# A change to a kernel

A Trainium2 kernel in raw Bass. Each change is traced through the code before it is run; then its result is given, and at the end why.

## The inputs

From the reference program:

~~~python
D_MODEL = 1024
BATCH = 1
SEQ = 512
DEPTH = 2
GRID_W = 64
CTX_LEN = 256
ROPE_THETA = 10000.0
RMS_EPS = 1e-6
GLA_HEADS = 4
GLA_DK = 64
GLA_DV = 128
GLA_RANK = 16
GLA_TAU = 16.0
GLA_CHUNK = 64
SWA_HEADS = 8
SWA_KV_HEADS = 2
SWA_HD = 64
WINDOW = 128
SWA_BLOCK = WINDOW
MLA_HEADS = 8
MLA_Q_RANK = 512
MLA_KV_RANK = 256
MLA_NOPE = 128
MLA_ROPE = 64
MLA_V = 128
MLA_BLOCK = 128
MLA_SCALE = (MLA_NOPE + MLA_ROPE) ** -0.5
N_EXPERTS = 64
TOP_K = 8
N_GROUPS = 8
TOPK_GROUPS = 4
D_EXPERT = 256
D_SHARED = 256
ROUTED_SCALE = 2.5
MOE_BLOCK = 128
EVEN_SPLITS = (GLA_HEADS * GLA_DK, GLA_HEADS * GLA_DK, GLA_HEADS * GLA_DV, GLA_HEADS * GLA_DV, GLA_RANK, GLA_RANK, SWA_HEADS * SWA_HD, SWA_KV_HEADS * SWA_HD, SWA_KV_HEADS * SWA_HD)
EVEN_IN = sum(EVEN_SPLITS)
EVEN_OUT = GLA_HEADS * GLA_DV + SWA_HEADS * SWA_HD
ODD_SPLITS = (MLA_Q_RANK, MLA_KV_RANK, MLA_ROPE)
ODD_IN = sum(ODD_SPLITS)
ODD_OUT = MLA_HEADS * MLA_V
N_EVEN = (DEPTH + 1) // 2
N_ODD = DEPTH // 2
~~~

The reference program's inputs, by name, type and shape:

~~~text
x: float32 [1, 512, 1024]
c: float32 [1, 1024]
ctx: float32 [1, 256, 1024]
c_ctx: float32 [1024]
w_mod: float32 [2, 1024, 6144]
b_mod: float32 [2, 6144]
g_mix_pre: float32 [2, 1024]
g_mix_post: float32 [2, 1024]
g_ffn_pre: float32 [2, 1024]
g_ffn_post: float32 [2, 1024]
w_in_e: float32 [1, 1024, 2336]
gla_wa2: float32 [1, 2, 16, 256]
gla_ba: float32 [1, 2, 256]
gla_norm: float32 [1, 128]
swa_sink: float32 [1, 8]
w_out_e: float32 [1, 1024, 1024]
w_in_o: float32 [1, 1024, 832]
mla_q_norm: float32 [1, 512]
mla_kv_norm: float32 [1, 256]
w_uq: float32 [1, 512, 1536]
w_ukv: float32 [1, 256, 2048]
w_out_o: float32 [1, 1024, 1024]
w_router: float32 [2, 1024, 64]
b_router: float32 [2, 64]
w_exp_gate: float32 [2, 64, 1024, 256]
w_exp_up: float32 [2, 64, 1024, 256]
w_exp_down: float32 [2, 64, 256, 1024]
w_sh_gate: float32 [2, 1024, 256]
w_sh_up: float32 [2, 1024, 256]
w_sh_down: float32 [2, 256, 1024]
~~~

## The kernel

This version passes the check below. Parts that the changes do not touch are left out, as marked.

~~~python
from contextlib import ExitStack
import numpy as np
import concourse.bass as bass
from concourse import mybir
F32 = mybir.dt.float32
I32 = mybir.dt.int32
ALU = mybir.AluOpType
ACT = mybir.ActivationFunctionType
AX = mybir.AxisListType.X
P = 128
D = 1024
KD = D // P
NCTX, NLAT = 256, 512
T = NCTX + NLAT
NT = T // P
CT = NCTX // P
# ... lines 17 to 19 left out
SH, SKV, SHD, WIN = 8, 2, 64, 128
# ... lines 21 to 39 left out
EXPERT_W = 2 * KD * DE + 2 * D
QUADS = 4
LOADED = 4
# ... lines 43 to 47 left out
class Phase:
# ... lines 49 to 58 left out
    def sb(self, name, shape, dt=F32):
        return self.stack.enter_context(self.nc.sbuf_tensor(self.tag + name, shape, dt))
    def ps(self, name, shape, dt=F32):
        return self.stack.enter_context(self.nc.psum_tensor(self.tag + name, shape, dt))
# ... lines 63 to 88 left out
def start(tr):
    nc, dr = tr.nc, tr.dram
    N = 2 * D // 512
    with Phase(nc) as ph:
# ... lines 93 to 103 left out
        with ph.block() as block:
            @block.sync
            def _(sp):
# ... lines 107 to 114 left out
                sp.dma_start(tr.ident[:], dr["c_ident"]).then_inc(h_loaded, 16)
# ... lines 116 to 121 left out
            def _(act):
# ... lines 123 to 132 left out
                nc.scalar.activation(rt[:], tr.h_ss[:], ACT.Sqrt, bias=tr.eps[:, 0:1], scale=1.0 / D).then_inc(rooted, 1)
# ... lines 134 to 166 left out
        self.tr, self.nc = tr, tr.nc
# ... lines 168 to 206 left out
def norm_transpose(tr, layer, uT, load_ahead):
    nc = tr.nc
    with Phase(nc) as ph:
        xn = [ph.sb(f"xn{i}", [P, D]) for i in range(2)]
        pt = [ph.ps(f"pt{i}", [P, 4, P]) for i in range(4)]
        scaled, turned, placed = ph.sem("scaled"), ph.sem("turned"), ph.sem("placed")
        placed_v = ph.sem("placed_v")
        with ph.block() as block:
# ... lines 215 to 218 left out
            def _(act):
                for t in range(NT):
                    s = 1 if t < CT else 0
                    act.wait_ge(turned, 2 * t + 2)
                    for k in range(4, 8):
                        nc.scalar.activation(uT[:, k, t * P:(t + 1) * P], pt[(2 * t + 1) % 4][:, k - 4, :],
                                             ACT.Identity, bias=tr.pre_shift[:, layer, k, s:s + 1],
                                             scale=tr.pre_scale[:, layer, k, s:s + 1]).then_inc(placed, 1)
            @block.vector
            def _(dve):
                def scale(t):
                    if t >= 2:
                        dve.wait_ge(turned, 2 * (t - 1))
                    nc.vector.tensor_scalar(xn[t % 2][:], tr.h[:, t, :], tr.h_rs[:, t:t + 1], None, ALU.mult) \
                        .then_inc(scaled, 1)
# ... lines 234 to 244 left out
            def _(pe):
                for t in range(NT):
                    pe.wait_ge(scaled, t + 1)
                    for half in range(2):
                        if t >= 2:
                            pe.wait_ge(placed if half else placed_v, 4 * (t - 1))
# ... lines 251 to 270 left out
def even_project(tr, uT, qkT, aT, sqT, skT, v, gs, sv, spare, decays, w, w_loaded):
# ... lines 272 to 285 left out
    MC, MBUF, ABUF = 256, 5, 4
    slices = [(0, n) for n in range(2 * D // MC, 6 * D // MC)] + [(1, n) for n in range(6 * D // MC)]
    items = [(i, s) for i, (layer, n) in enumerate(slices) for s in range(1 if layer and n >= 2 * D // MC else 2)]
# ... lines 289 to 294 left out
    with Phase(nc) as ph:
# ... lines 296 to 319 left out
        with ph.block() as block:
            @block.sync
            def _(sp):
# ... lines 323 to 327 left out
                for q in range(ROWS):
                    sp.wait_ge(stored[q], 16 * sum(m // 2 % ROWS == q for m in range(len(items))))
# ... lines 330 to 412 left out
ORDER = [list(range(NT)), list(range(CT))[::-1] + list(range(CT, NT))[::-1]]
# ... lines 414 to 481 left out
def gla_outputs(tr, spare, qa, qb, kb, v, sm, gs, cat):
    nc, dr = tr.nc, tr.dram
    with Phase(nc) as ph:
# ... lines 485 to 499 left out
        with ph.block() as block:
# ... lines 501 to 506 left out
            def _(pe):
# ... lines 508 to 516 left out
                def from_states(c):
                    if c >= 2:
                        pe.wait_ge(out_read, c - 1)
                    own = [d for d in range(2) if c != ORDER[d][0]]
                    for j in range(2):
                        for d in own:
                            x = 2 * d + j
                            mm = nc.tensor.matmul(op[c % 2][0][:, 2 * j:2 * j + 2, :], qa[:, x, c * P:(c + 1) * P],
                                                  sm[:, c, x, :, :], start=(d == own[0]), stop=(d == own[-1]))
# ... lines 526 to 582 left out
            def _(act):
# ... lines 584 to 588 left out
                nc.scalar.activation(rt[:], ss[:], ACT.Sqrt, bias=tr.eps[:, 0:1], scale=1.0 / GDV).then_inc(rooted, 1)
# ... lines 590 to 596 left out
def local_attention(tr, sqT, skT, sv, cat, qkT, aT, qa, kb, carry):
# ... lines 598 to 600 left out
    scale = float(SHD ** -0.5)
    rotating = [sqT[:, i, NCTX:T] for i in range(SH // 2)] + [skT[:, i, NCTX:T] for i in range(SKV)]
    def keys(t):
        if t < CT:
            return list(range(CT)), 0
        near = [j for j in (t - 1, t, t + 1) if CT <= j < NT]
        return list(range(CT)) + near, (1 if t == CT else 0)
    with Phase(nc) as ph:
        s = [ph.sb(f"s{i}", [P, SH, NK]) for i in range(2)]
        pT = ph.sb("pT", [P, CT + 3, SH, P])
# ... lines 611 to 622 left out
        reset = pT[:, CT + 2].rearrange("p h n -> p (h n)")[:, 0:T]
# ... lines 624 to 649 left out
        with ph.block() as block:
# ... lines 651 to 672 left out
            def _(pe):
                def score(t, head):
                    near = keys(t)[0][CT:]
# ... lines 676 to 681 left out
                    if t == CT and head == 0:
# ... lines 683 to 708 left out
                def turn_quad(n):
# ... lines 710 to 715 left out
                    for i in range(4):
                        mm = nc.tensor.transpose(turn[n % 2][:, i, :], s[t % 2][:, 4 * q + i, b * P:(b + 1) * P],
                                                 tr.ident[:])
# ... lines 719 to 731 left out
                def turn_back(t):
# ... lines 733 to 735 left out
                    for i in range(SH // SKV):
                        mm = nc.tensor.transpose(op[:, i, :, :].rearrange("p g e -> p (g e)"), oT[:, i, :], tr.ident[:])
# ... lines 738 to 755 left out
            def _(dve):
# ... lines 757 to 816 left out
                def decays_between(t, i):
                    if 1 <= t < CT + 1 and i in (2, 5):
# ... lines 819 to 828 left out
                def mask_scores(t, head):
                    nk = len(keys(t)[0]) * P
# ... lines 831 to 834 left out
                    nc.vector.tensor_tensor_reduce(s[t % 2][:, head, 0:nk], raw[n % 2][:, NCTX:NCTX + nk],
                                                   mask[:, keys(t)[1], 0:nk], 1.0, NEG, ALU.add, ALU.max,
                                                   top[:, t, head:head + 1]).then_inc(masked, 1)
                def maxima(t):
                    dve.wait_ge(masked, SH * (t + 1))
                    nc.vector.scalar_tensor_tensor(m[:, t, :], top[:, t, :], scale, sink[:], ALU.mult, ALU.max) \
# ... lines 841 to 883 left out
            def _(act):
                def exps(t):
                    nk = len(keys(t)[0]) * P
                    act.wait_ge(negated, t + 1)
                    for head in range(SH):
                        nc.scalar.activation(s[t % 2][:, head, 0:nk], s[t % 2][:, head, 0:nk], ACT.Exp,
                                             bias=nm[:, t, head:head + 1], scale=scale,
# ... lines 891 to 901 left out
                def log_decays():
                    for x in range(4):
                        act.wait_ge(absed, 2 * x + 2)
                        nc.scalar.activation(qa[:, x, :], qa[:, x, :], ACT.Exp, scale=-1.0).then_inc(exped, 1)
# ... lines 906 to 908 left out
                def factors(x):
                    act.wait_ge(relative, x + 2)
                    nc.scalar.activation(qa[:, x, :], kb[:, x, :], ACT.Exp, scale=1.0 / GTAU).then_inc(factor_q, 1)
                    act.wait_ge(factor_q, x + 1)
                    nc.scalar.activation(kb[:, x, :], kb[:, x, :], ACT.Exp, scale=-1.0 / GTAU).then_inc(factor_k, 1)
# ... lines 914 to 936 left out
                for d in range(2):
                    b = ORDER[d][0]
                    for lo, hi in ((0, b), (b + 1, NT)):
                        if lo < hi:
                            nc.scalar.activation(carry[:, d, lo:hi, :], carry[:, d, lo:hi, :], ACT.Exp, scale=1.0 / GTAU)
def even_mixer(tr, layer):
    nc = tr.nc
    with ExitStack() as st:
        def sb(name, shape):
            return st.enter_context(nc.sbuf_tensor(name, shape, F32))
        cat = sb("cat_e", [P, NT, D])
        with ExitStack() as st:
# ... lines 949 to 965 left out
            with ExitStack() as late:
# ... lines 967 to 973 left out
                mix_out(tr, layer, cat, tile_major(cat), list(range(NT)), w_out[:], out_loaded)
        feed_forward(tr, layer, cat, list(range(NT)))
def mod_vector(tr, layer, i, s):
    return tr.mod_row[layer, i, s:s + 1, :].to_broadcast([P, D])
def mix_out(tr, layer, cat, vT, tiles, w, w_loaded):
    nc = tr.nc
    n_t = len(tiles)
    kinds = [0, 1] if tiles[0] < CT else [0]
    with Phase(nc) as ph:
# ... lines 983 to 995 left out
        y_scaled, h_done, scaled, row_done = ph.sem("y_scaled"), ph.sem("h_done"), ph.sem("scaled"), ph.sem("row_done")
        row_stored = [ph.sem(f"row_stored{i}") for i in range(2)]
        v_turned, v_v, v_a = ph.sem("v_turned"), ph.sem("v_placed_v"), ph.sem("v_placed_a")
        with ph.block() as block:
            @block.sync
            def _(sp):
# ... lines 1002 to 1004 left out
                for n, t in enumerate(tiles):
# ... lines 1006 to 1010 left out
            def _(pe):
                def turn_cat(n):
                    for half in range(2):
                        if n:
                            pe.wait_ge(cat_a if half else cat_v, n)
                        for k in range(4):
                            mm = nc.tensor.transpose(cb[half][:, k, :], cat[:, tiles[n], half * 4 + k:D:KD], tr.ident[:])
                        mm.then_inc(cat_turned, 1)
                def turn_v(n):
                    pe.wait_ge(row_done, n + 1)
                    for half in range(2):
                        if n:
                            pe.wait_ge(v_a if half else v_v, n)
                        for k in range(4):
                            mm = nc.tensor.transpose(vb[half][:, k, :], row[n % 2][:, half * 4 + k:D:KD], tr.ident[:])
# ... lines 1026 to 1028 left out
                for n in range(n_t):
# ... lines 1030 to 1035 left out
                    for half in range(2):
                        for k in range(KD):
                            mm = nc.tensor.matmul(yb[n % 2][:, half * 512:(half + 1) * 512], cT[n % 2][:, k, :],
                                                  w[:, k, half * 512:(half + 1) * 512],
# ... lines 1040 to 1045 left out
            def _(act):
# ... lines 1047 to 1051 left out
                def root(n, which, src):
# ... lines 1053 to 1056 left out
                    nc.scalar.activation(rt[:, which, n:n + 1], ss[:, which, n:n + 1], ACT.Sqrt,
                                         bias=tr.eps[:, 0:1], scale=1.0 / D).then_inc(rooted, 1)
                def place_v(n):
                    act.wait_ge(v_turned, 2 * n + 2)
                    nc.scalar.copy(vT[:, tiles[n], 4:8, :], vb[1][:]).then_inc(v_a, 1)
                place_cat(0)
                for n, t in enumerate(tiles):
# ... lines 1064 to 1067 left out
                    act.wait_ge(h_done, n + 1)
# ... lines 1069 to 1073 left out
            def _(dve):
# ... lines 1075 to 1079 left out
                def place_v(n):
                    dve.wait_ge(v_turned, 2 * n + 1)
                    nc.vector.tensor_copy(vT[:, tiles[n], 0:4, :], vb[0][:]).then_inc(v_v, 1)
# ... lines 1083 to 1088 left out
                for n, t in enumerate(tiles):
                    s = 1 if t < CT else 0
# ... lines 1091 to 1098 left out
                    nc.vector.tensor_tensor(tr.h[:, t, :], tr.h[:, t, :], tmp[n % 2][:], ALU.add).then_inc(h_done, 1)
                    dve.wait_ge(h_done, n + 1)
                    invert(n, 1)
                    nc.vector.scalar_tensor_tensor(tmp[n % 2][:], tr.h[:, t, :], rs[:, 1, n:n + 1], mb[:, 1, s, :],
                                                   ALU.mult, ALU.mult).then_inc(scaled, 1)
# ... lines 1104 to 1107 left out
            def _(pool):
                pool.wait_ge(loaded, 16 * 3 * len(kinds))
                for n, t in enumerate(tiles):
                    s = 1 if t < CT else 0
                    pool.wait_ge(scaled, n + 1)
# ... lines 1113 to 1126 left out
def route(tr, layer, vT, picks, tiles, ring, xg, s_hT, s_sg, gu_landed, down_landed):
    nc, dr = tr.nc, tr.dram
    n_t = len(tiles)
    with Phase(nc) as ph:
        wr = ring[:, 0, 2048:2048 + KD * NE].rearrange("p (k e) -> p k e", k=KD)
        bias = ph.sb("bias", [P, NE])
        before, name = ph.sb("before", [P, P]), ph.sb("name", [P, NT, TOPK])
# ... lines 1134 to 1143 left out
        sel = ring[:, 0, 1024:1024 + n_t * NE].rearrange("p (n e) -> p n e", e=NE)
        chosen = ph.sb("chosen", [P, n_t + 1, NE])
        m8 = ring[:, 0, 512:512 + n_t * NG * 8].rearrange("p (n g x) -> p n g x", g=NG, x=8)
# ... lines 1147 to 1178 left out
        lT = ring[:, 0, 0:HALF * P].rearrange("p (n t) -> p n t", t=P)
        s_up = [ring[:, LOADED - 1, EXPERT_W - 512 * (i + 3):EXPERT_W - 512 * (i + 2)] for i in range(2)]
# ... lines 1181 to 1200 left out
        with ph.block() as block:
            @block.sync
            def _(sp):
# ... lines 1204 to 1213 left out
                for slot in range(LOADED - 1):
                    e = sp.value_load(tr.blocks[0:1, OWNERS_AT + slot:OWNERS_AT + slot + 1], min_val=0, max_val=NE - 1)
                    load_gate_up(sp, tr, layer, ring, gu_landed, e, slot)
                    load_down(sp, tr, layer, ring, down_landed, e, slot)
            @block.tensor
            def _(pe):
                pe.wait_ge(loaded, 32)
                for k in range(KD):
                    for hf in range(2):
                        lo = tiles[0] + hf * HALF
# ... lines 1224 to 1226 left out
                def shared_part(first, count):
                    for x in range(first, first + count):
# ... lines 1229 to 1235 left out
                        mm = shared_product(nc, s_gu[g % 3], ring, vT, tiles, parts[g], breadth, k)
# ... lines 1237 to 1240 left out
                for n in range(n_t):
                    side = slice((n // HALF) * NE, (n // HALF + 1) * NE)
                    mm = nc.tensor.transpose(lg[:, n // HALF, (n % HALF) * NE:(n % HALF + 1) * NE], lT[side, n % HALF, :], tr.ident[side, side])
# ... lines 1244 to 1259 left out
                if layer == 0:
                    for i in range(3):
                        mm = nc.tensor.matmul(owner[:, i, :], owners[:, i:i + 1], tr.ident[:], start=True, stop=True)
# ... lines 1263 to 1267 left out
                for n in range(n_t):
# ... lines 1269 to 1271 left out
                    for k in range(TOPK):
                        for hf in range(2):
                            half = slice(hf * P // 2, (hf + 1) * P // 2)
                            mm = nc.tensor.matmul(named[half, :], in_row[:, n % HOTS, k, half], in_block[:, n % HOTS, k, :],
# ... lines 1276 to 1282 left out
            def _(act):
                for i, x in enumerate(("w_sh_gate", "w_sh_up")):
                    d = ring[:, LOADED - 1, 0:2 * KD * DE].rearrange("p (i k n) -> p i k n", i=2, k=KD)[:, i]
# ... lines 1286 to 1308 left out
            def _(dve):
# ... lines 1310 to 1366 left out
                nc.vector.scalar_tensor_tensor(junk[0][:], subs[:], 1.0, tr.ident[:, 0:NE], ALU.mult, ALU.mult,
                                               accum_out=col["subs_col"][:])
                link(nc.vector.scalar_tensor_tensor(junk[1][:], order_key[:], 1.0, tr.ident[:, 0:NE], ALU.mult, ALU.mult,
# ... lines 1370 to 1416 left out
                nc.vector.tensor_scalar(kinds[:, 0, :], tr.ident[:, 0:NE], col["start_col"][:, 0:1], None, ALU.mult)
                nc.vector.tensor_scalar(kinds[:, 1, :], tr.ident[:, 0:NE], col["kind_col"][:, 0:1], None, ALU.mult) \
# ... lines 1419 to 1431 left out
                else:
# ... lines 1433 to 1447 left out
                    nc.vector.tensor_tensor(spread[:].rearrange("p (t x) -> p t x", x=9),
                                            set_row[:].unsqueeze(1).to_broadcast([P, SETS, 9]),
                                            tr.ident[:, 0:SETS].unsqueeze(2).to_broadcast([P, SETS, 9]), ALU.mult) \
# ... lines 1451 to 1502 left out
                for n, t in enumerate(tiles):
# ... lines 1504 to 1513 left out
                half = pair[:, 1:2]
                for at, m, a in ((PAIRS_AT, STEPS / 2, 0.0), (ROUNDS_AT, 1.0, 0.0), (LAST_ROUND_AT, 1.0, -1.0),
                                 (LAST_AT, float(STEPS), -1.0), (LAST_BUT_ONE_AT, float(STEPS), -2.0),
                                 (STORED_AT, 8.0 * STEPS, -16.0), (FREED_AT, 8.0 * STEPS, -8.0 * STEPS - 16.0)):
                    nc.vector.tensor_scalar(tr.blocks[0:1, at:at + 1], half, m, a, ALU.mult, ALU.add)
# ... lines 1519 to 1537 left out
def experts(tr, layer, cat, ring, xg, picks, tiles, s_hT, s_sg, gu_landed, down_landed):
# ... lines 1539 to 1542 left out
    steps = []
    for c, n in enumerate(PATTERN):
        steps += [(c, "whole"), (c, "split")] if n == 2 else [(c, "single")]
    n_t = len(tiles)
    BUFS, HELD = 12, 4
    vT = tile_major(cat)
# ... lines 1549 to 1557 stand in the diff
        junk = ph.sb("junk", [P, len(tiles), TOPK, NE])
        y_idx = [ph.sb(f"y_idx{i}", [P, 1], I32) for i in range(2)]
        idx = [ph.sb(f"idx{i}", [P, QUADS], I32) for i in range(2)]
        xT = [ph.sb(f"xT{i}", [P, KD, P]) for i in range(2)]
        sg, hid = [ph.sb(f"sg{i}", [P, DE]) for i in range(2)], [ph.sb(f"hid{i}", [P, DE]) for i in range(2)]
# ... lines 1563 to 1578 left out
        room = ring[:, 1:LOADED, :].rearrange("p s n -> p (s n)").rearrange("p (i n) -> p i n", n=D)
        got = [room[:, i, :] for i in range(BUFS)]
        fs, sq, h_sq = [room[:, BUFS + i, :] for i in range(2)], room[:, BUFS + 2, :], room[:, BUFS + 3, :]
        post = room[:, BUFS + 4:BUFS + 6, :]
        f = [xT[0][:].rearrange("p k n -> p (k n)"), xT[1][:].rearrange("p k n -> p (k n)"), xg[0][:], xg[1][:]]
        ss, rt, rs = ph.sb("ss", [P, n_t]), ph.sb("rt", [P, n_t]), ph.sb("rs", [P, n_t])
# ... lines 1585 to 1591 stand in the diff
        inverted, scaled, h_done, out_stored = ph.sem("inverted"), ph.sem("scaled"), ph.sem("h_done"), ph.sem("out_stored")
        s_done, s_lit, s_made = ph.sem("shared_done"), ph.sem("shared_lit"), ph.sem("shared_made")
        weights_ready, weighed, taken, s_y_done = (ph.sem(x) for x in ("weights_ready", "weighed", "taken", "s_y_done"))
        s_y_placed, shared_added = ph.sem("s_y_placed"), ph.sem("shared_added")
        def table(eng, at, low, high):
# ... lines 1597 to 1611 left out
        with ph.block() as block:
            @block.sync
            def _(sp):
                y = tr.rows_y.rearrange("(t p k) n -> t p k n", p=P, k=TOPK)
                sp.wait_ge(all_stored, 2)
                for j, (n, k) in enumerate(seq):
                    old = j - BUFS
                    if old in by_pe:
                        sp.wait_ge(taken, by_pe.index(old) + 1)
# ... lines 1621 to 1626 stand in the diff
                    if not first:
                        pool.wait_ge(gathered[q], i * 16 * QUADS)
                        pool.wait_ge(x_turned, g - 1)
                    nc.gpsimd.tensor_copy(idx[q][:], tr.slot_row[:, :, bass.ds(g, 1)].rearrange("p q g -> p (q g)")) \
                        .then_inc(copied, 1)
# ... lines 1632 to 1664 left out
                store(g, g + 1, 0)
                store(g + 1, g + 2, 1)
                before = table(pool, STORED_AT, 16, 16 * PAIRS)
                for q in range(2):
                    pool.wait_ge(stored[q], before + 16)
# ... lines 1670 to 1689 stand in the diff
                def gate_up_of(slot):
                    return ring[:, slot, 0:2 * KD * DE].rearrange("p (i k n) -> p i k n", i=2, k=KD)
                def down_of(slot):
                    return ring[:, slot, 2 * KD * DE:W].rearrange("p (k n) -> p k n", k=2)
                def gate_up_whole(q, g, slot, n):
# ... lines 1695 to 1700 left out
                def gate_up_split(q, g, slot, n, small):
# ... lines 1702 to 1706 left out
                    if small is not None:
                        wa = ring[:, bass.ds(small + slot, 1), 0:2 * KD * DE] \
                            .rearrange("p s (i k n) -> p (s i) k n", i=2, k=KD)
                    for k in range(KD):
                        first, last = k == 0, k == KD - 1
                        nc.tensor.matmul(gu[q][lower, :], xT[q][:, k, lower], wa[:, :, k, :], start=first, stop=last)
                        mm = nc.tensor.matmul(gu[q][upper, :], xT[q][:, k, upper], wb[:, :, k, :], start=first, stop=last)
# ... lines 1714 to 1720 left out
                def down_whole(q, g, slot, n, read):
                    wait_down(g, slot, n, read)
                    w = down_of(slot)
                    for half in range(2):
                        for k in range(2):
                            mm = nc.tensor.matmul(yb[half], hT[q][:, k, :], w[:, k, half * 512:(half + 1) * 512],
                                                  start=(k == 0), stop=(k == 1))
                    mm.then_inc(y_done, 1)
                def down_split(q, g, slot, n, small):
# ... lines 1730 to 1733 left out
                    if small is not None:
                        wa = ring[:, bass.ds(small + slot, 1), 2 * KD * DE:W].rearrange("p s (k n) -> p (s k) n", k=2)
                    for half in range(2):
                        cols = slice(half * 512, (half + 1) * 512)
                        for k in range(2):
                            nc.tensor.matmul(yb[half][lower, :], hT[q][:, k, lower], wa[:, k, cols],
                                             start=(k == 0), stop=(k == 1))
                            mm = nc.tensor.matmul(yb[half][upper, :], hT[q][:, k, upper], wb[:, k, cols],
                                                  start=(k == 0), stop=(k == 1))
                    mm.then_inc(y_done, 1)
                def turn_hidden(q, g):
                    pe.wait_ge(hid_ready, g + 1)
                    for k in range(2):
                        mm = nc.tensor.transpose(hb[:, k, :], hid[q][:, k:DE:2], tr.ident[:])
# ... lines 1748 to 1775 left out
                for x, g in enumerate(left):
                    for k in range(KD):
                        mm = shared_product(nc, s_gu[x], ring, vT, tiles, parts[g], breadth, k)
# ... lines 1779 to 1785 left out
                wd = ring[:, 0, 2 * KD * DE:EXPERT_W].rearrange("p (k n) -> p k n", k=2)
                def shared_down(n):
# ... lines 1788 to 1791 left out
                        steps = last_block(pe) + 1
                        pe.wait_ge(y_v, steps)
                        pe.wait_ge(y_a, steps)
                    if n >= 2:
                        pe.wait_ge(s_y_placed, n - 1)
                    for half in range(2):
# ... lines 1798 to 1818 stand in the diff
                    act.wait_ge(gu_done, g + 1)
                    nc.scalar.activation(sg[q][:], gu[q][:, 0:DE], ACT.Silu).then_inc(silu_done, 1)
                def read_y(q, g, n16):
                    act.wait_ge(y_done, g + 1)
                    if n16 is not None:
# ... lines 1824 to 1828 left out
                def load_couple(load, landed, couple, slot):
                    for i, e in enumerate(owners_of(couple)):
                        load(act, tr, layer, ring, landed, e, slot + i)
                def step_of(s, i, first=False, last=False, freed=None):
                    c = steps[s][0]
                    silu(s % 2, i * STEPS + s)
                    if s + 1 == STEPS or steps[s + 1][0] != c:
                        if not last or c + 2 < WIDTH:
# ... lines 1837 to 1839 left out
                    if s == 0:
                        read_y(1, i * STEPS - 1, freed if last else i * 8 * STEPS - 16)
# ... lines 1842 to 1847 left out
                    if then != c:
                        if not last or then + 2 < WIDTH:
# ... lines 1850 to 1852 left out
                def load_shared_down():
                    act.dma_start(ring[:, 0, 2 * KD * DE:W], dr["w_sh_down"][layer].rearrange("(p k) n -> p (k n)", k=2)) \
# ... lines 1855 to 1869 left out
                load_gate_up(act, tr, layer, ring, gu_landed, e, LOADED - 1)
                act.wait_ge(s_made, (len(left) + 1) // 2)
                load_down(act, tr, layer, ring, down_landed, e, LOADED - 1)
                for s in range(SAME or STEPS):
                    step_of(s, 0, first=True)
                rounds = table(act, LAST_ROUND_AT, FEWEST[0] - 1, MOST[0] - 1) if layer == 0 else round_count(act)
                each_pair(act, rounds, 1, 4 if layer == 0 else 3, turn_of, MOST[layer] + 1)
                n = table(act, LAST_ROUND_AT, FEWEST[layer] - 1, MOST[layer] - 1)
                freed = table(act, FREED_AT, 16, 16 * PAIRS)
                for s in range(SAME, STEPS):
# ... lines 1880 to 1891 stand in the diff
                    act.wait_ge(shared_added, n + 1)
                    if n:
                        act.wait_ge(squared, n)
                    nc.scalar.activation(sq, f[n % HELD], ACT.Square, accum_out=ss[:, n:n + 1]).then_inc(squared, 1)
                    act.wait_ge(squared, n + 1)
                    nc.scalar.activation(rt[:, n:n + 1], ss[:, n:n + 1], ACT.Sqrt, bias=tr.eps[:, 0:1],
                                         scale=1.0 / D).then_inc(rooted, 1)
                def square_h(n):
                    act.wait_ge(h_done, n + 1)
                    if n:
                        act.wait_ge(h_squared, n)
                    nc.scalar.activation(h_sq, tr.h[:, tiles[n], :], ACT.Square,
                                         accum_out=tr.h_ss[:, tiles[n]:tiles[n] + 1]).then_inc(h_squared, 1)
                for n in range(0, n_t, 2):
# ... lines 1906 to 1910 left out
                    if n >= 4 and not last:
# ... lines 1912 to 1915 left out
                if not last:
# ... lines 1917 to 1919 left out
                    nc.scalar.activation(h_rt[:], tr.h_ss[:], ACT.Sqrt, bias=tr.eps[:, 0:1], scale=1.0 / D) \
                        .then_inc(h_rooted, 1)
            @block.vector
            def _(dve):
# ... lines 1924 to 1942 left out
                def pick_weights(ns):
                    for n in ns:
                        for k in range(TOPK):
                            w = nc.vector.scalar_tensor_tensor(junk[:, n, k, :], dest[:, n, :], d8[:, n, k:k + 1], weight[:, n, :],
                                                               ALU.is_equal, ALU.mult, accum_out=tr.w8[:, n, k:k + 1])
# ... lines 1948 to 1957 left out
                third = (len(tiles) + 2) // 3
# ... lines 1959 to 1972 left out
                pick_weights(range(2 * third, len(tiles)))
# ... lines 1974 to 1985 left out
                def finish(n):
                    t = tiles[n]
                    if n == 0:
                        dve.wait_ge(post_loaded, 16 * len(kinds))
                    dve.wait_ge(rooted, n + 1)
                    nc.vector.reciprocal(rs[:, n:n + 1], rt[:, n:n + 1]).then_inc(inverted, 1)
                    dve.wait_ge(inverted, n + 1)
                    if n >= 2:
                        dve.wait_ge(h_done, n - 1)
# ... lines 1995 to 2004 stand in the diff
                    dve.wait_ge(fetched[j % BUFS], 16 * (j // BUFS + 1))
                    if k == 1:
                        if n >= HELD:
                            dve.wait_ge(scaled, n - HELD + 1)
                        nc.vector.tensor_scalar(ft, got[j % BUFS], tr.w8[:, n, k:k + 1], None, ALU.mult) \
                            .then_inc(added, 1)
                    else:
                        dve.wait_ge(added, d - 1)
                        nc.vector.scalar_tensor_tensor(ft, got[j % BUFS], tr.w8[:, n, k:k + 1], ft,
                                                       ALU.mult, ALU.add).then_inc(added, 1)
                    if k == TOPK - 1 and n % 2:
                        for i in (n - 1, n):
                            fi = f[i % HELD]
                            dve.wait_ge(added, d + i - n + 1)
                            dve.wait_ge(s_y_placed, i + 1)
                            nc.vector.tensor_tensor(fi, fi, cat[:, tiles[i], :], ALU.add).then_inc(shared_added, 1)
                    if k == 4 and n >= 2:
                        finish(n - 2)
                finish(n_t - 2)
                finish(n_t - 1)
                if not last:
                    dve.wait_ge(h_rooted, 1)
                    nc.vector.reciprocal(tr.h_rs[:], h_rt[:])
def load_gate_up(eng, tr, layer, ring, landed, e, slot):
    for i, name in enumerate(("w_exp_gate", "w_exp_up")):
        w_dram = tr.dram[name][layer].rearrange("e (p k) n -> p e k n", k=KD)
        d = ring[:, slot, 0:2 * KD * DE].rearrange("p (i k n) -> p i k n", i=2, k=KD)[:, i]
        eng.dma_start(d, w_dram[:, bass.ds(e, 1)].rearrange("p e k n -> p (e k) n")).then_inc(landed[slot], 16)
def load_down(eng, tr, layer, ring, landed, e, slot):
    w_dram = tr.dram["w_exp_down"][layer].rearrange("e (p k) n -> p e (k n)", k=2)
    eng.dma_start(ring[:, slot, 2 * KD * DE:EXPERT_W], w_dram[:, bass.ds(e, 1)].rearrange("p e n -> p (e n)")) \
        .then_inc(landed[slot], 16)
def feed_forward(tr, layer, cat, tiles):
    n_t = len(tiles)
    with ExitStack() as st:
        picks = [st.enter_context(tr.nc.sbuf_tensor(f"{x}{layer}", [P, n_t, n], F32))
                 for x, n in (("dest", NE), ("d8", TOPK), ("weight", NE))]
        ring = st.enter_context(tr.nc.sbuf_tensor(f"ring{layer}", [P, LOADED, EXPERT_W], F32))
# ... lines 2043 to 2046 left out
        s_sg = [ring[:, LOADED - 1, EXPERT_W - 512 * (i + 1):EXPERT_W - 512 * i] for i in range(2)]
        route(tr, layer, tile_major(cat), picks, tiles, ring, xg, s_hT, s_sg, gu_landed, down_landed)
        experts(tr, layer, cat, ring, xg, picks, tiles, s_hT, s_sg, gu_landed, down_landed)
# ... lines 2050 to 2053 left out
def shared_product(nc, out, ring, vT, tiles, part, breadth, k):
    h, f, i = part
    w = ring[:, LOADED - 1, 0:2 * KD * DE].rearrange("p (i k n) -> p i k n", i=2, k=KD)
    lo = tiles[0] + h * breadth
# ... lines 2058 to 2068 left out
def odd_project(tr, uT, cqT, ckvT, krT, w, w_loaded, load_ahead):
# ... lines 2070 to 2072 left out
    with Phase(nc) as ph:
# ... lines 2074 to 2085 left out
        with ph.block() as block:
# ... lines 2087 to 2092 left out
            def _(pe):
# ... lines 2094 to 2099 left out
                def down(t):
# ... lines 2101 to 2103 left out
                    if t >= CT:
# ... lines 2105 to 2111 left out
                def turn(t):
# ... lines 2113 to 2115 left out
                    if t >= CT:
                        for k in range(KQ):
                            nc.tensor.transpose(tq[:, k, :], row[t % 2][:, k:MQR:KQ], tr.ident[:])
                    for k in range(KK):
                        mm = nc.tensor.transpose(tk[:, k, :], row[t % 2][:, MQR + k:MQR + MKR:KK], tr.ident[:])
# ... lines 2121 to 2127 left out
            def _(act):
# ... lines 2129 to 2132 left out
                for t in range(NT):
                    act.wait_ge(down_done, t + 1)
                    for i, (src, width) in enumerate(((qb[t % 2][:], MQR), (kb[t % 2][:, 0:MKR], MKR))):
                        if i == 0 and t < CT:
# ... lines 2137 to 2143 left out
                        nc.scalar.activation(rt[:, t, i:i + 1], ss[:, t, i:i + 1], ACT.Sqrt, bias=tr.eps[:, 0:1],
                                             scale=1.0 / width).then_inc(rooted, 1)
            @block.vector
            def _(dve):
                dve.wait_ge(loaded, 32)
                n = 0
                def place(t):
                    dve.wait_ge(turned, t + 1)
                    if t >= CT:
                        q = t - CT
# ... lines 2154 to 2158 left out
                for t in range(NT):
                    first = 0 if t >= CT else 1
# ... lines 2161 to 2166 left out
                    if t >= CT:
# ... lines 2168 to 2173 left out
def latent_up(tr, cqT, ckvT, qnT, qrT, knT, krT, v, wn, wr, q_loaded):
# ... lines 2175 to 2184 left out
    with Phase(nc) as ph:
# ... lines 2186 to 2202 left out
        with ph.block() as block:
# ... lines 2204 to 2216 left out
            def _(pe):
                def swap_halves(n):
                    if n == 0:
                        pe.wait_ge(rope_loaded, 32)
                    else:
                        at = jobs.index(("qr", n - 1, 0))
# ... lines 2223 to 2276 left out
def latent_attention(tr, qnT, qrT, knT, krT, v, cat, spare, load_ahead):
    nc = tr.nc
    QT = NLAT // P
# ... lines 2280 to 2292 left out
    with Phase(nc) as ph:
        p = [[ph.sb(f"p{i}{x}", [P, T]) for x in range(2)] for i in range(2)]
        own = ph.sb("pT", [P, 2 * NT, NLAT])
# ... lines 2296 to 2306 left out
        room = [[first[:, 0:4], first[:, 4:8], first[:, 8:10], first[:, 10:12]],
                [own[:, 0:4], own[:, 4:8], own[:, 8:10], own[:, 10:12]],
                [qnT[:, 0:4], used_k[:, 0:4], used_k[:, 4:6], qrT[:, 0:2]],
                [own[:, 0:4], own[:, 4:8], own[:, 8:10], own[:, 10:12]]]
# ... lines 2311 to 2314 left out
        with ph.block() as block:
# ... lines 2316 to 2320 left out
            def _(pe):
# ... lines 2322 to 2337 left out
                def turn_probs(u, x):
# ... lines 2339 to 2342 left out
                    for c, (i, b) in enumerate(parts[x]):
                        mm = nc.tensor.transpose(turn[n % 2][:, c, :], p[u % 2][i][:, b * P:(b + 1) * P], tr.ident[:])
                    mm.then_inc(turned, 1)
                def values(couple, piece):
                    i, bs = piece // 2, range(piece % 2 * 3, piece % 2 * 3 + 3)
                    h = couple * 2 + i
                    if piece == 0:
                        last = at["probs", couple * QT + QT - 1, 2]
                        pe.wait_ge(placed_v, drains.count(last + 1, "dve"))
                        pe.wait_ge(placed_a, drains.count(last + 1, "act"))
# ... lines 2353 to 2360 left out
                def turn_back(couple, i):
# ... lines 2362 to 2364 left out
                    for qt in range(QT):
                        mm = nc.tensor.transpose(turn[n % 2][:, qt, :], oT[i][:, qt, :], tr.ident[:])
# ... lines 2367 to 2389 left out
            def _(dve):
# ... lines 2391 to 2404 left out
                def norm(couple, i):
# ... lines 2406 to 2412 left out
                    nc.vector.tensor_tensor(cat[:, CT:NT, h * MV:(h + 1) * MV], turn[n % 2][:],
# ... lines 2414 to 2428 left out
            def _(act):
                def exp(u):
                    for i, (h, qt) in enumerate(heads(u)):
# ... lines 2432 to 2434 left out
                        nc.scalar.activation(p[u % 2][i][:], raw[i][:, 0:T], ACT.Exp, bias=nm[:, h, qt:qt + 1], scale=MSCALE,
# ... lines 2436 to 2460 left out
def odd_mixer(tr, layer):
    nc = tr.nc
    with ExitStack() as st:
        def sb(name, shape):
            return st.enter_context(nc.sbuf_tensor(name, shape, F32))
        cat = sb("cat_o", [P, NT, D])
        with ExitStack() as st:
# ... lines 2468 to 2474 left out
            with ExitStack() as st:
                qnT, qrT = sb("qnT", [P, MH, NLAT]), sb("qrT", [P, MH // 2, NLAT])
                knT, krT, v = sb("knT", [P, MH, T]), sb("krT", [P, T]), sb("v_o", [P, NT, MH * MV])
                with ExitStack() as st:
                    cqT, ckvT = sb("cqT", [P, MQR // P, NLAT]), sb("ckvT", [P, MKR // P, T])
                    with nc.sbuf_tensor("uT_o", [P, KD, T], F32) as uT:
# ... lines 2481 to 2486 left out
            mix_out(tr, layer, cat, tile_major(cat), list(range(CT, NT)), w, out_loaded)
        feed_forward(tr, layer, cat, list(range(CT, NT)))
def build(nc, dram, out):
    tr = Trunk(nc, dram, out)
    with ExitStack() as st:
        def sb(name, shape, dt=F32):
            return st.enter_context(nc.sbuf_tensor(name, shape, dt))
        Phase.opened = 0
        tr.h = sb("h", [P, NT, D])
        tr.slot_pair = sb("slot_pair", [P, MAXBLK + 8], I32)
        tr.slot_row, tr.blocks = sb("slot_row", [P, QUADS, MAXBLK + 8], I32), sb("blocks", [1, TABLE], I32)
        tr.w8 = sb("w8", [P, NT, TOPK])
        tr.pre_scale, tr.pre_shift = sb("pre_scale", [P, DEPTH, KD, 2]), sb("pre_shift", [P, DEPTH, KD, 2])
        tr.silu_c = sb("silu_c", [P, KD, 2])
        tr.h_ss, tr.h_rs = sb("h_ss", [P, NT]), sb("h_rs", [P, NT])
        tr.ident, tr.ones, tr.eps = sb("ident", [P, P]), sb("ones", [P, P]), sb("eps", [P, 1])
        tr.mod_raw = nc.dram_tensor("mod_raw", [DEPTH, 2, 6 * D], F32)
        tr.mod_row = nc.dram_tensor("mod_row", [DEPTH, 4, 2, D], F32)
        tr.rows_x = nc.dram_tensor("rows_x", [T, D], F32)
        tr.rows_y = nc.dram_tensor("rows_y", [T * TOPK, D], F32)
# ... lines 2507 to 2513 left out
def _constants():
# ... lines 2515 to 2521 left out
    half = SHD // 2
    swap = np.zeros((P, P), f32)
    for o in range(P):
        if o % SHD < half:
            swap[o + half, o] = -1.0
        else:
            swap[o - half, o] = 1.0
# ... lines 2529 to 2559 left out
def kernel(**inputs):
# ... lines 2561 to 2565 left out
    for name, a in {**given, **_constants()}.items():
# ... lines 2567 to 2572 left out
~~~

## The check

Each version is built for the chip and then run in the instruction-level simulator with its race detector on. The run must end, and the outputs must be finite and agree with the reference within bounds. A version can fail by a data race, a semaphore race, a deadlock, NaN or inf, wrong values, a read of memory that it has not written, or a refusal by the build. The simulator fills memory that was never written with NaN and refuses most reads of bytes that still belong to an earlier tile.

## Change 1, to the kernel above

~~~diff
--- before.py
+++ after.py
@@ -1549,9 +1549,10 @@
     seq = [(n + i, k) for n in range(0, n_t, 2) for k in range(TOPK) for i in range(2)]
     last = layer == DEPTH - 1
     kinds = [0, 1] if tiles[0] < CT else [0]
-    FOR_PE = (0, 2, 5)
-    by_dve = [j for j, (n, k) in enumerate(seq) if k not in FOR_PE]
-    by_pe = [j for j, (n, k) in enumerate(seq) if k in FOR_PE]
+    for_pe = [(0, 2, 5) if n < n_t - 2 else (0, 2, 4, 6) for n in range(n_t)]
+    by_dve = [j for j, (n, k) in enumerate(seq) if k not in for_pe[n]]
+    by_pe = [j for j, (n, k) in enumerate(seq) if k in for_pe[n]]
+    weighed_at = {nk: x for x, nk in enumerate((n, k) for n in range(n_t) for k in for_pe[n])}
     parts, breadth = shared_parts(n_t)
     left = range(len(parts) - (3, 1)[layer], len(parts))
     with Phase(nc) as ph:
@@ -1585,7 +1586,7 @@
         h_rt = ph.sb("h_rt", [P, NT])
         y_of = [y4[:, 2:4, :], y4[:, 0:2, :]]
         s_gu = [y4[:, 2, :], y4[:, 3, :], y4[:, 1, :]]
-        weigh = ring[:, 0, 0:n_t * len(FOR_PE) * P].rearrange("p (x m) -> p x m", m=P)
+        weigh = ring[:, 0, 0:len(weighed_at) * P].rearrange("p (x m) -> p x m", m=P)
         post_loaded, fetched = ph.sem("post_loaded"), [ph.sem(f"fetched{i}") for i in range(BUFS)]
         added, squared, rooted = ph.sem("added"), ph.sem("squared"), ph.sem("rooted")
         h_squared, h_rooted = ph.sem("h_squared"), ph.sem("h_rooted")
@@ -1621,6 +1622,11 @@
                     if old in by_dve:
                         sp.wait_ge(added, by_dve.index(old) + 1)
                     sp.dma_start(got[j % BUFS], y[tiles[n], :, k, :]).then_inc(fetched[j % BUFS], 16)
+                if last:
+                    for n, t in enumerate(tiles):
+                        sp.wait_ge(h_done, n + 1)
+                        sp.dma_start(tr.out[0, (t - CT) * P:(t - CT + 1) * P, :], tr.h[:, t, :]).then_inc(out_stored, 16)
+                    sp.wait_ge(out_stored, 16 * n_t)
             @block.gpsimd
             def _(pool):
                 def gather(g, q, i, first):
@@ -1670,20 +1676,6 @@
                     pool.sem_inc(all_stored, 1)
                 for s in kinds:
                     pool.dma_start(post[:, s, :], mod_vector(tr, layer, 3, s)).then_inc(post_loaded, 16)
-                def add_h(n):
-                    t = tiles[n]
-                    pool.wait_ge(scaled, n + 1)
-                    nc.gpsimd.tensor_tensor(tr.h[:, t, :], tr.h[:, t, :], fs[n % 2], ALU.add).then_inc(h_done, 1)
-                    if last:
-                        pool.wait_ge(h_done, n + 1)
-                        pool.dma_start(tr.out[0, (t - CT) * P:(t - CT + 1) * P, :], tr.h[:, t, :]).then_inc(out_stored, 16)
-                for n in range(n_t - 2):
-                    add_h(n)
-                if last:
-                    for n, t in list(enumerate(tiles))[-2:]:
-                        pool.wait_ge(h_done, n + 1)
-                        pool.dma_start(tr.out[0, (t - CT) * P:(t - CT + 1) * P, :], tr.h[:, t, :]).then_inc(out_stored, 16)
-                    pool.wait_ge(out_stored, 16 * n_t)
             @block.tensor
             def _(pe):
                 lower, upper = slice(0, SUB), slice(SUB, P)
@@ -1798,21 +1790,21 @@
                         for k in range(2):
                             nc.tensor.matmul(y_of[n % 2][:, half, :], s_hT[:, k, n, :], wd[:, k, half * 512:(half + 1) * 512],
                                              start=(k == 0), stop=False)
-                def choice(n, x):
-                    d, j = n * len(FOR_PE) + x, seq.index((n, FOR_PE[x]))
-                    if n == 0 and x == 0:
+                def choice(n, k):
+                    j, own = seq.index((n, k)), for_pe[n]
+                    if (n, k) == (0, own[0]):
                         pe.wait_ge(weighed, 1)
                     pe.wait_ge(fetched[j % BUFS], 16 * (j // BUFS + 1))
                     for half in range(2):
-                        mm = nc.tensor.matmul(y_of[n % 2][:, half, :], weigh[:, d, :], got[j % BUFS][:, half * 512:(half + 1) * 512],
-                                              start=False, stop=(x == len(FOR_PE) - 1))
+                        mm = nc.tensor.matmul(y_of[n % 2][:, half, :], weigh[:, weighed_at[n, k], :],
+                                              got[j % BUFS][:, half * 512:(half + 1) * 512], start=False, stop=(k == own[-1]))
                     mm.then_inc(taken, 1)
                 for n in range(0, n_t, 2):
                     shared_down(n)
                     shared_down(n + 1)
-                    for x in range(len(FOR_PE)):
-                        choice(n, x)
-                        choice(n + 1, x)
+                    for k in for_pe[n]:
+                        choice(n, k)
+                        choice(n + 1, k)
             @block.scalar
             def _(act):
                 def silu(q, g):
@@ -1880,12 +1872,11 @@
                     step_of(s, n, last=True, freed=freed)
                 read_y(1, last_block(act), table(act, STORED_AT, 16, 16 * PAIRS))
                 act.wait_ge(weights_ready, 1)
-                for n in range(n_t):
-                    for x, k in enumerate(FOR_PE):
-                        w = nc.scalar.activation(weigh[:, n * len(FOR_PE) + x, :], tr.ident[:], ACT.Copy, scale=tr.w8[:, n, k:k + 1])
+                for (n, k), x in weighed_at.items():
+                    w = nc.scalar.activation(weigh[:, x, :], tr.ident[:], ACT.Copy, scale=tr.w8[:, n, k:k + 1])
                 w.then_inc(weighed, 1)
                 def place_y(n):
-                    act.wait_ge(taken, (n - n % 2) * len(FOR_PE) + 2 * len(FOR_PE) - 1 + n % 2)
+                    act.wait_ge(taken, by_pe.index(seq.index((n, for_pe[n][-1]))) + 1)
                     nc.scalar.copy(cat[:, tiles[n], :].rearrange("p (i n) -> p i n", i=2),
                                    y_of[n % 2]).then_inc(s_y_placed, 1)
                 def root(n):
@@ -1995,10 +1986,8 @@
                     nc.vector.scalar_tensor_tensor(fs[n % 2], f[n % HELD], rs[:, n:n + 1],
                                                    post[:, 1 if t < CT else 0, :], ALU.mult, ALU.mult) \
                         .then_inc(scaled, 1)
-                    if n >= n_t - 2:
-                        dve.wait_ge(scaled, n + 1)
-                        dve.wait_ge(h_done, n)
-                        nc.vector.tensor_tensor(tr.h[:, t, :], tr.h[:, t, :], fs[n % 2], ALU.add).then_inc(h_done, 1)
+                    dve.wait_ge(scaled, n + 1)
+                    nc.vector.tensor_tensor(tr.h[:, t, :], tr.h[:, t, :], fs[n % 2], ALU.add).then_inc(h_done, 1)
                 for d, j in enumerate(by_dve):
                     n, k = seq[j]
                     ft = f[n % HELD]
~~~

### Trace

1. The hunks in diff order.
 - 1549: `FOR_PE` becomes the per-tile list `for_pe`. `by_dve` and `by_pe` are re-derived, and `weighed_at` is new.
 - 1585: `weigh` over `ring[:, 0, ...]` is sized by `len(weighed_at)`.
 - 1621: the sync queue gains the final stores of `tr.h`, with waits on `h_done` and increments of `out_stored`.
 - 1670: the Pool `add_h` and the Pool stores go, with their waits on `scaled`, `h_done` and `out_stored`.
 - 1798: `choice(n, k)` replaces `choice(n, x)`, touching `y_of`, `weigh`, `got` and `taken`.
 - 1880: ACT fills `weigh` through `weighed_at`; the `taken` target in `place_y` changes.
 - 1995: in `finish`, VectorE adds to `tr.h` for every tile and increments `h_done`.

2. Shapes of `weigh`. Layer 0 calls `feed_forward` with `list(range(NT))`, so n_t = 6. `for_pe` is (0, 2, 5) for n = 0 to 3 and (0, 2, 4, 6) for n = 4, 5. `weighed_at` has 4·3 + 2·4 = 20 entries, so `weigh` covers 20·128 = 2560 elements of slot 0. Layer 1 has n_t = 4, giving 14 entries and 1792 elements. `wd` begins at 2·KD·DE = 4096 with DE = 256 (`D_EXPERT`). Does the larger `weigh` reach `wd`? 2560 is below 4096, so it does not. ACT writes it after `read_y(1, last_block(act), ...)`, which waits on the last block's `y_done`, by which time the slot's gate/up matmuls are past. This closes.

3. Order of `choice` against `by_pe`. `seq` for the pair (0, 1) is (0,0),(1,0),(0,1),(1,1), and so on. `by_pe` is then (0,0),(1,0),(0,2),(1,2),(0,5),(1,5). PE runs `for k in for_pe[n]: choice(n, k); choice(n + 1, k)`, the same order; both tiles of a pair share one tuple because n_t is even. So `taken` reaches x+1 exactly when `by_pe[x]` is done, and the sync queue's `by_pe.index(old) + 1` still fits.

4. `place_y` targets. n = 0: (0,5) has index 4, target 5; the old formula gave 0 + 6 - 1 + 0 = 5. n = 1: 6. n = 4: twelve entries precede the last pair and (4,6) is the seventh of it, so the index is 18 and the target 19. n = 5: target 20. Each is the tile's own last product, where `stop=(k == own[-1])` also falls. This closes.

5. The accumulation on VectorE. `by_dve` holds k = 1, 3, 4, 6, 7 for n below 4, and k = 1, 3, 5, 7 for n = 4, 5. k = 1 remains the first and k = 7 the last, so `if k == 1` starts `ft` and `if k == TOPK - 1 and n % 2` adds the shared part. The predecessor on the same tile is still two places back, which `dve.wait_ge(added, d - 1)` covers. Does anything else in this loop key on k? Yes: the unchanged line `if k == 4 and n >= 2: finish(n - 2)`. That goes to step 6.

6. The calls of `finish`, by hand, n_t = 6. The loop body runs only for entries of `by_dve`.
 - n = 0, 1: k = 4 is met but n >= 2 is false.
 - n = 2, 3: k = 4 is in `by_dve`, so `finish(0)` and `finish(1)` run.
 - n = 4, 5: k = 4 is now in `for_pe`, so it never appears in `by_dve`. `finish(2)` and `finish(3)` are not emitted.
 - After the loop: `finish(n_t - 2)` and `finish(n_t - 1)`, that is `finish(4)` and `finish(5)`.
 Is there another call that would supply tiles 2 and 3? The VectorE text from `for d, j in enumerate(by_dve)` to `h_rooted` is printed in full and has none; Pool's `add_h` is removed as well.

7. Semaphores on entry to `finish(4)`. `inverted` is incremented once per `finish` by `reciprocal(...).then_inc(inverted, 1)`, so it stands at 2. `h_done`, now incremented only by the add inside `finish`, stands at 2. `finish(4)` waits `rooted >= 5`; ACT may or may not provide that, since part of its tile loop is left out. If it does, the reciprocal raises `inverted` to 3, and the next line `dve.wait_ge(inverted, n + 1)` asks for 5. No other printed line raises `inverted`. The wait can never be met. Beyond it stands `wait_ge(h_done, 3)` with a value of 2, equally unmet.

8. Could VectorE stop before that? For n = 4 and 5 at k = 1 the waits are `scaled >= 1` and `scaled >= 2`; `finish(0)` and `finish(1)` have given 2, so these pass. ACT's `square_h(2)` would wait `h_done >= 3` and also hang. Either way the stop is on layer 0, in every schedule.

9. Layer 1 alone: n_t = 4, `for_pe` is the four-tuple for n = 2, 3, so `finish(0)` and `finish(1)` are missing there. `finish(2)` would wait `rooted >= 3`, then `inverted >= 3` with a value of 1. The same stop, never reached since layer 0 stops first.

10. The remaining places. In `finish`, the add into `tr.h` follows `dve.wait_ge(scaled, n + 1)`, so the same-engine read of `fs` is held behind its write; the Trainium skill warns that VectorE program order alone does not make such a read safe, and the wait supplies what is needed. Reuse of `fs[n % 2]` waits `h_done >= n - 1`. Each tile's `tr.h` slice is distinct. The sync stores wait `h_done >= n + 1` and end on `out_stored`, from an SBUF source, legal on that queue. No race shows before the stop.

11. Weighing. The races asked about all close by named waits, and no space or operand fault shows. The missing `finish(2)` and `finish(3)` are certain on every schedule: counting semaphores `inverted` and `h_done` fall two short and VectorE waits for ever in layer 0. The forecast is a hang.

Verdict before the run: it deadlocks (chance of passing: 3 in 100).

### Result

The version deadlocked.

~~~text
DeadlockException: Deadlock detected!
simulate(): machine quiescent with 5 timeline(s) still parked — deadlock:
  Core 0: DVE waits for an instruction of its own.
  The program has branches, so an instruction said to be still to come may never run.
  Core 0: DVE is stuck at I-7408 (EventSemaphore, just before kernel.py:1986): p9_inverted (Sem145) is 3 and must be >= 5. DVE I-7413 (Reciprocal, kernel.py:1982) would add 1, but comes 3 instructions after this wait, on the same engine.
  Core 0: SP is stuck at I-7433 (EventSemaphore, just after kernel.py:1624): barrier_Pool_Activation_PE_DVE_SP_release (Sem97) is 0 and must be >= 1. PL I-7436 (EventSemaphore, just before kernel.py:74) would add 4, but comes 1 instruction after I-7435, where PL is stuck; 15 more instructions would add to it.
  Core 0: ACT is stuck at I-7086 (EventSemaphore, just before kernel.py:1894): p9_h_done (Sem147) is 2 and must be >= 3. DVE I-7411 (TensorTensor, kernel.py:1990) would add 1, but comes 2 instructions after I-7408, where DVE is stuck; 1 more instruction would add to it.
  Core 0: PL is stuck at I-7435 (EventSemaphore, just before kernel.py:74): barrier_Pool_Activation_PE_DVE_SP_gather (Sem96) is 2 and must be >= 4. ACT I-7426 (Drain, just after kernel.py:1911) would add 1, but comes 10 instructions after I-7086, where ACT is stuck; 61 more instructions would add to it.
  ... the rest is left out
~~~

## Trying a fix

Steps 6 to 8 found this: DVE's `p9_inverted` is 3 against 5, and ACT's `p9_h_done` is 2 against 3. `for_pe` starves `k == 4`. The repair must trigger `finish(2)` and `finish(3)` on a last-pair DVE product; 5 is nearest and preserves the split.

~~~diff
--- before.py
+++ after.py
@@ -2008,5 +2008,5 @@
                             dve.wait_ge(s_y_placed, i + 1)
                             nc.vector.tensor_tensor(fi, fi, cat[:, tiles[i], :], ALU.add).then_inc(shared_added, 1)
-                    if k == 4 and n >= 2:
+                    if k == (5 if 4 in for_pe[n] else 4) and n >= 2:
                         finish(n - 2)
                 finish(n_t - 2)
~~~

Every tile from 2 on now meets its trigger once: six finishes in layer 0, four in layer 1, in ascending order, so `inverted`, `scaled` and `h_done` reach every printed target. `finish(2)` needs only a root whose `shared_added` was issued one pair earlier, so no cycle appears. The remaining risk is a race or ordering fault in the moved adds and stores that the hang hid, or in ACT's left-out tile loop. Chance of passing: 91 in 100.

The patched version passed the check.

The pass shows that both layers end with correct outputs and no reported race; the patched version was not run on a chip. The patch cures the fault and gives up no part of the change. "5 is nearest" is false: 3 is as near to 4 and also stays in `by_dve`. "must trigger" on a last-pair product is too strong: the two calls might also follow the loop, if the left-out ACT lines allow it.

## Why change 1 failed

The rule comes from the code: a wait needs as many increments as its number, so every numbered `finish` has to be called, and in order. In the passing kernel `FOR_PE = (0, 2, 5)` left k = 4 to VectorE for every tile, which kept the trigger alive. A chip would hang too; the Trainium skill's page on debugging hangs lists unsatisfiable semaphore waits as a cause (not run).

The trace in hindsight. Steps 6 and 7 decided it, and both hold: the first ran the loop over `by_dve`, the second carried the counts to `inverted`. A recount gives the trace's 20 and 14 entries and its `place_y` targets 19 and 20.

The failing run settles step 7's doubt over the left-out part of ACT's loop: `rooted` did reach 5, since DVE had passed that wait. It also shows ACT parked as step 8 said of `square_h(2)`. Step 2's closing on ring slot 0 leans on partly left-out `read_y` lines; the patched version's pass reports no race there. Layer 1, step 9, was not reached by the failing version, but the patched version ran it to the end.

To carry over. When a change redistributes loop indices between engines, run every remaining test on that index, such as a trigger on one k, over the new list for each tile, and count how often the triggered calls are emitted against the waits that number them.
